# A change to a kernel

A Trainium2 kernel in Tile. Each change is traced through the code before it is run; then its result is given, and at the end why.

## The inputs

From the reference program:

~~~python
D_MODEL = 1024
BATCH = 1
SEQ = 512
DEPTH = 2
MEM_LEN = 256
HEAD_DIM = 64
N_CONV_GROUPS = 6
CONV_CH = N_CONV_GROUPS * HEAD_DIM
CONV_WIDTH = 31
N_Q_HEADS = 6
N_KV_HEADS = 2
SWA_Q = N_Q_HEADS * HEAD_DIM
SWA_KV = N_KV_HEADS * HEAD_DIM
WINDOW = 128
BLOCK = 128
N_MEM_HEADS = 4
MEM_W = N_MEM_HEADS * HEAD_DIM
D_MIX = CONV_CH + SWA_Q + MEM_W
D_IN = 2 * CONV_CH + SWA_Q + 2 * SWA_KV + MEM_W
D_FF = 2816
ROPE_THETA = 10000.0
EPS = 1e-6
kernel_name = "hymba_style_conformer_swa_memory_macaron"
_drawn_inputs = setup_inputs
def setup_inputs(seed: int = 0) -> dict:
    key = jax.random.key(seed)
    ks = iter(jax.random.split(key, 32))
    f32 = jnp.float32
    def w(shape, fan_in):
        return jax.random.normal(next(ks), shape, f32) * (fan_in ** -0.5)
    def gain(shape):
        return 1.0 + 0.02 * jax.random.normal(next(ks), shape, f32)
    def bias(shape):
        return 0.02 * jax.random.normal(next(ks), shape, f32)
    L = DEPTH
    x = jax.random.normal(next(ks), (BATCH, SEQ, D_MODEL), f32)
    mem = jax.random.normal(next(ks), (BATCH, MEM_LEN, D_MODEL), f32)
    positions = jnp.broadcast_to(jnp.arange(SEQ, dtype=jnp.int32)[None, :], (BATCH, SEQ))
    return {
        "x": x,
        "mem": mem,
        "positions": positions,
        "ffn1_norm": gain((L, D_MODEL)),
        "ffn1_w1": w((L, D_MODEL, D_FF), D_MODEL),
        "ffn1_w3": w((L, D_MODEL, D_FF), D_MODEL),
        "ffn1_w2": w((L, D_FF, D_MODEL), D_FF),
        "mix_norm": gain((L, D_MODEL)),
        "w_in": w((L, D_MODEL, D_IN), D_MODEL),
        "conv_w": w((L, CONV_WIDTH, CONV_CH), CONV_WIDTH),
        "conv_b": bias((L, CONV_CH)),
        "conv_ln_g": gain((L, CONV_CH)),
        "conv_ln_b": bias((L, CONV_CH)),
        "swa_q_norm": gain((L, HEAD_DIM)),
        "swa_k_norm": gain((L, HEAD_DIM)),
        "swa_sinks": jax.random.normal(next(ks), (L, N_Q_HEADS), f32),
        "mem_norm": gain((L, D_MODEL)),
        "w_mem_kv": w((L, D_MODEL, 2 * MEM_W), D_MODEL),
        "mem_q_norm": gain((L, HEAD_DIM)),
        "mem_k_norm": gain((L, HEAD_DIM)),
        "w_out": w((L, D_MIX, D_MODEL), D_MIX),
        "ffn2_norm": gain((L, D_MODEL)),
        "ffn2_w1": w((L, D_MODEL, D_FF), D_MODEL),
        "ffn2_w3": w((L, D_MODEL, D_FF), D_MODEL),
        "ffn2_w2": w((L, D_FF, D_MODEL), D_FF),
        "final_norm": gain((L, D_MODEL)),
    }
def setup_inputs(seed=0):
    import zlib
    import numpy as np
    out = dict(_drawn_inputs(seed))
    spreads = {}
    factors = {'ffn1_norm': 4.298,
     'mix_norm': 4.484,
     'conv_ln_g': 4.572,
     'conv_ln_b': 5.1,
     'swa_q_norm': 8.0,
     'swa_k_norm': 8.0,
     'swa_sinks': 27.8,
     'mem_norm': 8.0,
     'mem_q_norm': 8.0,
     'mem_k_norm': 8.0,
     'ffn2_norm': 5.182,
     'conv_b': 2.765}
    for name, (base, spread) in spreads.items():
        noise = np.random.default_rng([zlib.crc32(name.encode()), seed]).standard_normal(out[name].shape)
        drawn = base * np.exp(spread * noise) if base else spread * noise
        out[name] = __import__('jax').numpy.asarray(drawn.astype(out[name].dtype))
    for name, factor in factors.items():
        out[name] = (out[name] * factor).astype(out[name].dtype)
    return out
~~~

## The kernel

This version passes the check below. Parts that the changes do not touch are left out, as marked.

~~~python
import math
from contextlib import ExitStack, nullcontext
import numpy as np
import concourse.bass as bass
import concourse.tile as tile
from concourse import mybir
from concourse._compat import with_exitstack
F32 = mybir.dt.float32
F32R = mybir.dt.float32r
I32 = mybir.dt.int32
AF = mybir.ActivationFunctionType
ALU = mybir.AluOpType
AX = mybir.AxisListType
ALL = slice(None)
P = 128
D = 1024
S = 512
L = 2
MEM = 256
KD = D // P
NT = S // P
FF = 2816
NF = FF // P
QUARTERS = ((0, 6), (6, 6), (12, 6), (18, 4))
CC = 3
TAPS = 31
PAD = TAPS - 1
CCH = 384
NH = 6
NM = 4
HD = 64
EPS = 1e-6
NEG = -1e30
HEADS = (0, 3, 1, 4, 2, 5)
N_FFN1, N_MIX, N_FFN2, N_FIN, N_MEM = range(5)
UNIT = 1024
NC_SMALL = CC * TAPS + 3 * CC
ROW = 4 * HD + NH
PI2 = 2.0 * math.pi
MAGIC = 12582912.0
ORDER = "c00 c01 c10 c11 q0 q1 q2 q3 Q0 c20 Q1 c21 Q2 v0 v1 Q3 g0 V1 v2 v3 a t s"
ALONE = 13
EARLY = 59
LATER = (1, 3, 3, 3, 1, 2, 2, 1, 1, 2)
def cut(v, bits):
    m, e = math.frexp(v)
    return math.ldexp(math.floor(m * 2**bits), e - bits)
def parts(v):
    a = cut(v, 12)
    b = cut(v - a, 12)
    return a, b, float(np.float32(v - a - b))
@with_exitstack
def trunk(ctx: ExitStack, tc: tile.TileContext, xT, memT, pos, w1a, w3a, w2a, w1b, w3b, w2b,
          wconv, wqk, wvm, wmem, wout, gains, small, rows, consts, out):
    nc = tc.nc
    V, G, A, T = nc.vector, nc.gpsimd, nc.scalar, nc.tensor
    const = ctx.enter_context(tc.tile_pool(name="const", bufs=1))
    res = ctx.enter_context(tc.tile_pool(name="res", bufs=1))
    wst = ctx.enter_context(tc.tile_pool(name="wst", bufs=4))
    gp = ctx.enter_context(tc.tile_pool(name="gp", bufs=4))
    tmp = ctx.enter_context(tc.tile_pool(name="tmp", bufs=4))
    sml = ctx.enter_context(tc.tile_pool(name="sml", bufs=4))
    ps_mm = ctx.enter_context(tc.tile_pool(name="ps_mm", bufs=3, space=bass.MemoryType.PSUM))
    ps_ax = ctx.enter_context(tc.tile_pool(name="ps_ax", bufs=2, space=bass.MemoryType.PSUM))
    turn, tail, hold = [0], [None], {}
    def queued():
        return tc.issue_after(tail[0].ins)
    def mm():
        turn[0] += 1
        return bank([P, S], "mm" if turn[0] % 4 else "cf")
    def bank(shape, tag):
        if tag == "mm":
            return ps_mm.tile(shape, F32, tag=tag, name=tag)
        return ps_ax.tile(shape, F32, tag=tag, name=tag, bufs=1 if tag == "cf" else 2)
    def tm(name, tag="t", bufs=None):
        return tmp.tile([P, S], F32, tag=tag, name=name, **({"bufs": bufs} if bufs else {}))
    def sm(n, name, tag="s", bufs=9):
        return sml.tile([P, 8], F32, tag=tag, name=name, bufs=bufs)[:, 0:n]
    def raw_tile(src, cols):
        raw = wst.tile([P, UNIT], F32, tag="raw", name="raw", bufs=3)
        nc.sync.dma_start(raw[:, 0:cols], src)
        return raw
    h = res.tile([P, KD, S], F32, name="h")
    gn = const.tile([P, L, 5, KD], F32, name="gn")
    nc.sync.dma_start(gn, gains)
    first = []
    for w in (w1a, w3a):
        first.append(wst.tile([P, UNIT], F32, tag="raw", name="raw", bufs=3))
# ... lines 89 to 95 left out
    cst = const.tile([P, P + 256 + 32], F32, name="cst")
# ... lines 97 to 100 left out
    par = const.tile([P, L, NC_SMALL], F32, name="par")
    nc.sync.dma_start(par, small)
    rw = const.tile([P, L, ROW], F32, name="rw")
    nc.sync.dma_start(rw, rows)
    posi = const.tile([P, NT], I32, name="posi")
    nc.sync.dma_start(posi, pos)
    onesq = const.tile([P, P], F32, name="onesq")
    V.memset(onesq, 1.0)
    nhalf = const.tile([P, 8], F32, name="nhalf")
    V.memset(nhalf, -0.5)
    ypad = const.tile([P, CC, PAD + S], F32, name="ypad")
    G.memset(ypad[:, :, 0:PAD], 0.0)
    onec = onesq[:, 0:1]
    A.activation(sm(1, "silu"), onec, AF.Silu)
    nsink = const.tile([P, L, NH], F32, name="nsink")
    V.tensor_scalar(out=nsink, in0=rw[:, :, 4 * HD : 4 * HD + NH], scalar1=-1.0, scalar2=None, op0=ALU.mult)
    def split(hi, lo, x, on):
        a = A.activation(hi, x, AF.Copy)
        return a, on.tensor_tensor(out=lo, in0=x, in1=hi.bitcast(F32), op=ALU.subtract)
    def split_by_dma(hi, lo, x, src):
        A.activation(hi, x, AF.Copy)
        A.activation(lo, x, AF.Copy, scale=-1.0)
        G.dma_start(lo, src, accum_op=ALU.add)
    def split_scaled(hi, lo, x, col):
        a = A.activation(hi, x, AF.Copy, scale=col)
        V.scalar_tensor_tensor(out=lo, in0=x, scalar=col, in1=hi.bitcast(F32), op0=ALU.mult, op1=ALU.subtract)
        return a
    def pair():
        return (wst.tile([P, UNIT], F32R, tag="whi", name="whi"), wst.tile([P, UNIT], F32R, tag="wlo", name="wlo"))
    def weights(src, cols, on, own=None):
        hi, lo = own or pair()
        if first:
            raw = first.pop(0)
            for c in halves:
                split(hi[:, c], lo[:, c], raw[:, c], V)
            return hi, lo
        raw = raw_tile(src, cols)
        if on is G:
            split_by_dma(hi[:, 0:cols], lo[:, 0:cols], raw[:, 0:cols], src)
        else:
            split(hi[:, 0:cols], lo[:, 0:cols], raw[:, 0:cols], on)
        return hi, lo
    def mm3(ps, a, b, first, last, **more):
        T.matmul(ps, a[0], b[0], start=first, stop=False, **more)
        T.matmul(ps, a[0], b[1], start=False, stop=False, **more)
        tail[0] = T.matmul(ps, a[1], b[0], start=False, stop=last, **more)
    def at(p, *idx):
        return tuple(x[idx] for x in p)
    def blk(k, n=P):
        return slice(k * n, (k + 1) * n)
    def project(ps, w, x, ks=range(KD)):
        for k in ks:
            mm3(ps, at(w, ALL, blk(k)), at(x, ALL, k, ALL), k == 0, k == KD - 1)
    def rsq(v, n, r=None):
        r = sm(n, f"rsq{n}") if r is None else r
        rsq.at = G.tensor_tensor(out=r, in0=v, in1=nhalf[:, 0:n], op=ALU.pow)
        return r
    def col_sums(st, tag="cf"):
        ss = bank([P, 4], tag)
        for i, x in enumerate(st.sums):
            for t in range(st.n // P):
                tail[0] = T.matmul(ss[:, t : t + 1], x[:, blk(t)], onec, start=i == t == 0, stop=i == len(st.sums) - 1, skip_group_check=True)
        return ss
    def rms_cols(st, width, tag="cf", out=None):
        ss, n = col_sums(st, tag), st.n // P
        v = sm(n, f"ms{n}")
        st.ms = V.tensor_scalar(out=v, in0=ss[:, 0:n], scalar1=1.0 / width, scalar2=EPS, op0=ALU.mult, op1=ALU.add)
        return rsq(v, n, out)
    def spread(r):
        pr = bank([P, S], "pt")
        for t in range(NT):
            tail[0] = T.matmul(pr[:, blk(t)], r[:, t : t + 1].to_broadcast([P, P]), ident, start=True, stop=True)
        return pr
    def kept(pr, tag, on=A):
        R = res.tile([P, S], F32, tag=tag, name=tag)
        if on is A:
            kept.at = A.activation(R, pr, AF.Copy)
        else:
            on.tensor_copy(R, pr)
        return R
    class Stat:
        def __init__(self, tag, n=S, on=None):
            self.sums, self.tag, self.n, self.on = [], tag, n, on
        def square(self, out, src, scale):
            if self.on:
                return self.on.tensor_tensor(out=out, in0=src, in1=src, op=ALU.mult)
            return A.activation(out, src, AF.Square, scale=scale)
        def add(self, src, scale=1.0, last=False):
            if not self.sums:
                self.sums.append(res.tile([P, S], F32, tag=self.tag, name=self.tag)[:, 0 : self.n])
                self.at = self.square(self.sums[0], src, scale)
                return
            sq = tm("sq", "sq", 2)[:, 0 : self.n]
            self.at = self.square(sq, src, scale)
            if last:
                self.sums.append(sq)
            else:
                V.tensor_tensor(out=self.sums[0], in0=self.sums[0], in1=sq, op=ALU.add)
    def operand():
        return (res.tile([P, KD, S], F32R, tag="xhi", name="xhi"), res.tile([P, KD, S], F32R, tag="xlo", name="xlo"))
    class Next:
        def __init__(self, gain, *stats):
            self.x, self.gain, self.stats = operand(), gain, stats
        def __call__(self, d):
            self.at = split_scaled(self.x[0][:, d, :], self.x[1][:, d, :], h[:, d, :], self.gain[:, d : d + 1])
            for s, scale in self.stats:
                s.add(h[:, d, :], 1.0 if scale is None else scale[:, d : d + 1])
    QW = 512
    QT = 256
    PLAIN = 4
    def normed(gain, R):
        n = [gp.tile([P, 2, S], F32, tag=("ghi", "glo")[i % 2], name="n") for i in range(KD // 2)]
        for k in range(KD):
            V.scalar_tensor_tensor(out=n[k // 2][:, k % 2], in0=h[:, k, :], scalar=gain[:, k : k + 1], in1=R, op0=ALU.mult, op1=ALU.mult)
        return n
    class Seven:
        def __init__(self, n):
            self.n = n
            self.m = {}
        def quarter(self, half, i, t):
            return self.n[2 * half + i][:, :, blk(t, QT)]
        def first(self):
            near = (res.tile([P, 3, 4, QT], F32R, tag="nsh", name="mh"), res.tile([P, 3, 4, QT], F32R, tag="nsl", name="ml"))
            for i, j in enumerate((1, 2, 6)):
                self.m[j] = at(near, ALL, i)
            self.plain(1, 0, 0)
            self.plain(2, 1, 0)
            f = self.sum((0, 1), (1, 1), ALU.subtract)
            self.sum(f, (0, 0), ALU.subtract, f)
            self.cut(6, f)
        def sum(self, a, b, op, out=None):
            out = tmp.tile([P, UNIT], F32, tag="g", name="msum", bufs=2) if out is None else out
            for i in range(2):
                z = out[:, blk(i, 512)].rearrange("p (k t) -> p k t", k=2)
                V.tensor_tensor(out=z, in0=self.quarter(a[0], i, a[1]) if isinstance(a, tuple) else z, in1=self.quarter(b[0], i, b[1]), op=op)
            return out
        def plain(self, j, half, t):
            for i in range(2):
                hi, lo = at(self.m[j], ALL, blk(i, 2))
                split(hi, lo, self.quarter(half, i, t), V)
        def cut(self, j, f):
            hi, lo = (x.rearrange("p k t -> p (k t)") for x in self.m[j])
            split(hi, lo, f, V)
        def rest(self):
            far = tuple(x.rearrange("p k (u t) -> p (k u) t", t=QT) for x in operand())
            for i, j in enumerate((3, 5, 7, 4)):
                self.m[j] = at(far, ALL, blk(i, 4))
            self.plain(3, 1, 1)
            self.cut(5, self.sum((0, 0), (0, 1), ALU.subtract))
            f = self.sum((1, 1), (0, 1), ALU.subtract)
            self.cut(7, f)
            self.sum(f, (0, 0), ALU.add, f)
            self.sum(f, (1, 0), ALU.subtract, f)
            self.cut(4, f)
    def gated_pair():
        return (gp.tile([P, 2, S], F32R, tag="ghi", name="ghi"), gp.tile([P, 2, S], F32R, tag="glo", name="glo"))
    def gated():
        p = gated_pair()
        return [at(p, ALL, i, ALL) for i in range(2)]
    def unit(x):
        p = pair()
        split(p[0], p[1], x, V)
        return p
    def up_pair(l, w13, f, M):
        raw = [raw_tile(w13[i][l, f], D) for i in range(2)]
        X = []
        for i in range(2):
            x = wst.tile([P, UNIT], F32, tag="aux", name="wsum", bufs=3)
# ... lines 269 to 271 left out
        z = wst.tile([P, UNIT], F32, tag="raw", name="raw", bufs=3)
# ... lines 273 to 276 left out
        x0, x1 = blk(0, QT), blk(1, QT)
        def product(ps, w, half, j, first=False):
            for k in range(4):
                mm3(ps, at(w, ALL, blk(4 * half + k)), at(M.m[j], ALL, k), first and k == 0, k == 3, skip_group_check=True)
        u, g = (tmp.tile([P, 2, S], F32, tag=t, name=t, bufs=n) for t, n in (("u", 1), ("g", 2)))
        part = [tm("part", "sq", 2) for _ in range(2)]
        to = (u, g)
        def add(out, a, b):
            V.tensor_tensor(out=out, in0=a, in1=b, op=ALU.add)
        for i in range(2):
            w = unit(raw[i])
            product(xy[i][:, x0], w, 0, 1, first=True)
            product(xy[i][:, x1], w, 1, 2)
            A.activation(part[i], xy[i], AF.Copy)
# ... lines 291 to 293 left out
        for i in range(2):
            w = unit(raw[i])
            product(xy[i][:, x0], w, 0, 6)
            A.activation(part[i][:, x1], xy[i][:, x0], AF.Copy)
            product(zv[i][:, x0], w, 1, 3, first=True)
        for i in range(2):
            w = unit(X[i])
# ... lines 301 to 308 left out
        out = gated()
        for n, sign in enumerate((1.0, -1.0)):
            A.activation(u[:, n], u[:, n], AF.Silu, scale=sign)
        M.gated = V.tensor_tensor(out=g, in0=g, in1=u, op=ALU.mult)
        for n, sign in enumerate((1.0, -1.0)):
            hi, lo = out[n]
            A.activation(hi, g[:, n], AF.Copy, scale=sign)
            V.scalar_tensor_tensor(out=lo, in0=g[:, n], scalar=sign, in1=hi.bitcast(F32), op0=ALU.mult, op1=ALU.subtract)
        return out
    def ffn(l, w13, w2, x, sums, factors, last, at_product, aside=None, closing=None):
        def up(f, i):
            ps = bank([P, S], "po" if 2 * f + i in (3, 4) else "mm")
            with ExitStack() as held:
                for o in hold.get(2 * f + i, ()):
                    held.enter_context(tc.issue_after(o.ins))
                w = weights(w13[i][l, f], 1024, V if f == 0 or f < 3 and l == 0 and w13[0] is w1a else G)
            project(ps, w, x)
            return ps
        def gate(pp, R, u, g, hi, lo):
            V.tensor_tensor(out=u, in0=pp[0], in1=R, op=ALU.mult)
            A.activation(u, u, AF.Silu)
            V.tensor_tensor(out=g, in0=pp[1], in1=R, op=ALU.mult)
            V.tensor_tensor(out=g, in0=g, in1=u, op=ALU.mult)
            split(hi, lo, g, V)
        g, products = {}, []
        for f in range(0, PLAIN, 2):
            g[f], g[f + 1] = gated()
        if first:
            w = [weights(None, 1024, V) for _ in range(2)]
            products = [bank([P, S], "mm") for _ in range(2)]
            for k in range(KD):
                for i in range(2):
                    mm3(products[i], at(w[i], ALL, blk(k)), at(x, ALL, k, ALL), k == 0, k == KD - 1)
        while len(products) < at_product:
            products.append(up(len(products) // 2, len(products) % 2))
        with queued():
            r = sums()
        with queued():
            products.append(up(at_product // 2, at_product % 2))
        with queued():
            gain, R, after = factors(r)
        M = Seven(normed(gain, R))
        with queued():
            for f in range(0, PLAIN, 2):
                u, v = (tmp.tile([P, 2, S], F32, tag=t, name=t, bufs=n) for t, n in (("u", 1), ("g", 2)))
                for j in range(2):
                    while len(products) < 2 * (f + j) + 2:
                        products.append(up(len(products) // 2, len(products) % 2))
                    gate(products[2 * (f + j) :], R, u[:, j], v[:, j], *g[f + j])
                if not f:
                    M.first()
        M.rest()
        hold.clear()
        for q, (f0, nf) in enumerate(QUARTERS):
            ahead = 2 if q + 1 < len(QUARTERS) else 0
            for f in range(f0, f0 + nf + ahead, 2):
                if f not in g:
                    g[f], g[f + 1] = up_pair(l, w13, f, M)
                    if f == PLAIN:
# ... lines 368 to 370 left out
            def begin(d):
                w = weights(w2[l, d, :, f0 * P : (f0 + nf) * P], nf * P, V)
                ps = bank([P, S], "mm")
                for j in range(nf - 2):
                    mm3(ps, at(w, ALL, blk(j)), g[f0 + j], j == 0, False)
                begun.append((ps, w))
            for d in range(KD if ahead or not closing else KD - 2):
                while len(begun) < (d + 1 if ahead or d else 3):
                    with nullcontext() if ahead or d else queued():
                        begin(len(begun))
                ps, w = begun[d]
                for j in range(nf - 2, nf):
                    mm3(ps, at(w, ALL, blk(j)), g[f0 + j], False, j == nf - 1)
                if not q and rescale:
                    with tc.issue_after((added if d else M.gated).ins):
                        rescale(d)
# ... lines 387 to 394 left out
    cs = const.tile([P, NT, 32], F32, name="cs")
    sn = const.tile([P, NT, 32], F32, name="sn")
    def rope_tables():
        n = [P, NT, 32]
        w1, w2 = (ypad[:, c, PAD:] for c in range(2))
        a, a1, a0, k, r, q, z, ang = (x[:, blk(i)].rearrange("p (t e) -> p t e", t=NT) for x in (w1, w2) for i in range(4))
        def rnd(dst, src, mul):
            V.tensor_scalar(out=dst, in0=src, scalar1=mul, scalar2=MAGIC, op0=ALU.mult, op1=ALU.add)
            V.tensor_scalar(out=dst, in0=dst, scalar1=-MAGIC, scalar2=None, op0=ALU.add)
        def mad(dst, x, c, y):
            V.scalar_tensor_tensor(out=dst, in0=x, scalar=c, in1=y, op0=ALU.mult, op1=ALU.add)
# ... lines 406 to 408 left out
        C = parts(PI2)
# ... lines 410 to 416 left out
        for x, unit in ((a0, 4096.0), (a1, 4096.0 * 1024.0)):
            Q = parts(math.fmod(unit, PI2))
# ... lines 419 to 426 left out
        def fold(dst, shift):
            V.tensor_scalar(out=dst, in0=r, scalar1=shift, scalar2=None, op0=ALU.add)
            rnd(k, dst, 1.0 / PI2)
            for c in C:
                mad(dst, k, -c, dst)
            V.tensor_scalar(out=dst, in0=dst, scalar1=3.1415925, scalar2=-3.1415925, op0=ALU.min, op1=ALU.max)
# ... lines 433 to 436 left out
    mT = res.tile([P, 2, MEM], F32, name="mT")
    mvn = res.tile([P, 2, NM, HD + 1], F32, name="mvn")
    G.memset(mvn[:, :, :, HD : HD + 1], 1.0)
    maskr = res.tile([P, P + 256], F32R, name="maskr")
# ... lines 441 to 443 left out
    rmem = const.tile([P, 2], F32, name="rmem")
    def heads(x):
        return x.rearrange("p (h e) -> p h e", e=HD)
    def head_scale(ps, col, n, out=None):
        sq = tm("hsq", "sq", 2)[:, 0 : n * HD]
        A.activation(sq, ps, AF.Square, scale=col)
        ss, v = sm(n, f"hs{n}"), sm(n, f"hv{n}")
        V.tensor_reduce(out=ss, in_=heads(sq), axis=AX.X, op=ALU.add)
        V.tensor_scalar(out=v, in0=ss, scalar1=1.0 / HD, scalar2=EPS, op0=ALU.mult, op1=ALU.add)
        if out is None:
            return rsq(v, n)
        G.tensor_tensor(out=out, in0=v, in1=nhalf[:, 0:n], op=ALU.pow)
    def per_head(x, r, n):
        V.tensor_tensor(out=heads(x), in0=heads(x), in1=r.unsqueeze(2).to_broadcast([P, n, HD]), op=ALU.mult)
    def row(l, i):
        return rw[:, l, i * HD : (i + 1) * HD]
    cg = res.tile([P, NT, 2, 2, 32], F32, name="cg")
    sg = res.tile([P, NT, 2, 2, 32], F32, name="sg")
    gmem = const.tile([P, HD], F32, name="gmem")
    def tables(l):
        n = [P, NT, 2, 32]
        for i in range(2):
            g = row(l, i).rearrange("p (s e) -> p s e", s=2)
            V.tensor_tensor(out=cg[:, :, i], in0=cs.unsqueeze(2).to_broadcast(n), in1=g.unsqueeze(1).to_broadcast(n), op=ALU.mult)
            for half, sign in ((0, -1.0), (1, 1.0)):
                V.scalar_tensor_tensor(out=sg[:, :, i, half], in0=sn, scalar=sign,
                                       in1=g[:, 1 - half : 2 - half, :].to_broadcast([P, NT, 32]), op0=ALU.mult, op1=ALU.mult)
        V.tensor_tensor(out=gmem, in0=row(l, 2), in1=row(l, 3), op=ALU.mult)
    def to_columns(dst, src, n, tag="pt"):
        pt = bank([P, n, P], tag)
        for c in range(n):
            tail[0] = T.transpose(pt[:, c, :], src[:, blk(c)], ident)
        if dst is not None:
            A.activation(dst, pt[:, 0 : dst.shape[1], :], AF.Copy)
        return pt
    def memory(l):
        st = Stat("st", MEM) if l == 0 else None
# ... lines 481 to 497 left out
            V.tensor_copy(rmem, rms_cols(st, D, "mm"))
# ... lines 499 to 506 left out
    def prepare(l, after):
        with tc.issue_after(after.ins):
            if l == 0:
                rope_tables()
            tables(l)
        memory(l)
    def mixer(l, x, st, last):
        o = CC * TAPS
        conv_w = par[:, l, 0:o].rearrange("p (c j) -> p c j", c=CC)
        conv_b, ln_g, ln_b = (par[:, l, o + i * CC : o + (i + 1) * CC] for i in range(3))
        sink = rw[:, l, 4 * HD : 4 * HD + NH]
        here = res.tile([P, 3 * 1024], F32, tag="nsh", name="here")
        there = res.tile([P, 3 * 1024], F32, tag="nsl", name="there")
        qT = here[:, 0:1536].rearrange("p (c s) -> p c s", c=CC)
        kT = here[:, 1536:2048]
        vn = here[:, 2048 : 2048 + NT * 2 * (HD + 1)].rearrange("p (t i e) -> p t i e", t=NT, i=2)
        qmT = there[:, 0:1024].rearrange("p (i s) -> p i s", i=2)
        cv = there[:, 1024:2560].rearrange("p (c s) -> p c s", c=CC)
        G.memset(vn[:, :, :, HD : HD + 1], 1.0)
        scratch = [wst.tile([P, UNIT], F32, tag="aux", name=f"aux{i}", bufs=3) for i in range(3)]
        uu = tmp.tile([P, 2, S], F32, tag="u", name="uu", bufs=1)
        query = [tmp.tile([P, 2, S], F32, tag="g", name="query", bufs=2) for _ in range(2)]
        third = tm("pr", "pr", 1)
        rings = {"pr": [uu[:, 0], uu[:, 1], third], "ptb": [scratch[0][:, blk(i, S)] for i in range(2)],
                 "yn": [scratch[1][:, blk(i, CCH)] for i in range(2)], "cv": [scratch[2][:, blk(i, S)] for i in range(2)]}
        def ring(name):
            r = rings[name]
            r.append(r.pop(0))
            return r[-1]
        R, rc = None, const.tile([P, NT], F32, tag="rc", name="rc")
        ww = {}
        def spare():
            return tuple(z.rearrange("p i s -> p (i s)") for z in gated_pair())
        biased, raised, ended, turning = {}, {}, [], []
        def conv_half(c, i):
            nonlocal R
            ps = mm()
            with tc.issue_after((opened[0] if c == 2 else st.ms if i else st.at).ins) if c else nullcontext():
                w = weights(wconv[l, c, i], 1024, V if c < 2 else G)
            if (c, i) == (0, 1):
                with queued():
                    project(ps, w, x, range(5))
                with queued():
                    R = kept(spread(rc), "R", V)
                with queued():
                    project(ps, w, x, range(5, KD))
            else:
                with queued():
                    project(ps, w, x)
            if c == i == 0:
                with queued():
                    rms_cols(st, D, out=rc)
            halves.append((c, i, ps))
            while halves and R is not None:
                gate(*halves.pop(0))
        halves, opened = [], []
        def gate(c, i, ps):
            u = ypad[:, c, PAD:]
            if not i:
                V.tensor_tensor(out=u, in0=ps, in1=R, op=ALU.mult)
                return
            s = ring("cv")
            V.tensor_tensor(out=s, in0=ps, in1=R, op=ALU.mult)
            opened.append(A.activation(s, s, AF.Sigmoid))
            V.tensor_tensor(out=u, in0=u, in1=s, op=ALU.mult)
        rq = const.tile([P, NT, 8], F32, tag="rq", name="rq")
        rm = const.tile([P, NT, NM], F32, tag="rm", name="rm")
        def queries(t):
            if not t:
                ww["q"] = []
                for i in range(4):
                    with tc.issue_after((opened[0] if i == 3 else st.ms).ins):
                        ww["q"].append(weights(wqk[l, i], 1024, V if i < 2 else G, spare()))
            ps = mm()
            with queued():
                for k in range(KD):
                    mm3(ps, at(x, ALL, k, blk(t)), at(ww["q"][k // 2], ALL, blk(k % 2, 512)), k == 0, k == KD - 1)
            q, q2 = query[t // 2][:, t % 2], uu[:, t % 2]
            A.activation(q, ps, AF.Copy, scale=rc[:, t : t + 1])
            head_scale(ps, rc[:, t : t + 1], 8, rq[:, t, :])
            qv, q2v = (z.rearrange("p (h s e) -> p h s e", s=2, e=32) for z in (q, q2))
            for i, (h0, n) in enumerate(((0, NH), (NH, 2))):
                for half in range(2):
                    G.tensor_tensor(out=q2v[:, h0 : h0 + n, half, :], in0=qv[:, h0 : h0 + n, 1 - half, :],
                                    in1=sg[:, t, i, half].unsqueeze(1).to_broadcast([P, n, 32]), op=ALU.mult)
            for i, (h0, n) in enumerate(((0, NH), (NH, 2))):
                z = heads(q)[:, h0 : h0 + n, :]
                V.tensor_tensor(out=z, in0=z, in1=cg[:, t, i].rearrange("p s e -> p (s e)").unsqueeze(1).to_broadcast([P, n, HD]),
                                op=ALU.mult)
            V.tensor_tensor(out=q, in0=q, in1=q2, op=ALU.add)
            per_head(q[:, CCH:], rq[:, t, NH:], 2)
        keyed = []
        def query_columns(t):
            with queued():
                pt = to_columns(qT[:, :, blk(t)], query[t // 2][:, t % 2], 4)
            keyed.append(A.activation(kT[:, blk(t)], pt[:, CC, :], AF.Copy, scale=HD**-0.5))
        def memory_query(t):
            return (scratch[0] if t < 2 else query[0][:, 0])[:, blk(t % 2, 256)]
# ... lines 605 to 617 left out
        def value_columns(t):
            with queued():
                to_columns(qmT[:, :, blk(t)], memory_query(t), 2)
        yy, y, sunk = [], [], []
        nmw, esw = (const.tile([P, NT, 2, CC], F32, tag=t, name=t) for t in ("nmw", "esw"))
        nmr = const.tile([P, NT, 2, 2], F32, tag="nmr", name="nmr")
        by_half = lambda z: z.rearrange("p (c i) -> p i c", i=2)
        sinks, nsinks = by_half(sink), by_half(nsink[:, l, :])
        def scored(kind, pairs):
            n = len(pairs)
            b, c = pairs[0]
            W = P if kind == "w" and not b else 2 * P
# ... lines 630 to 664 left out
        def powers(kind, b, c, scores, W):
            pr = ring("pr").rearrange("p (i k) -> p i k", i=2)
            nm, rr = (nmw, rq) if kind == "w" else (nmr, rm)
            for i in range(2):
                n = 2 * c + i
                raised[kind, b, c] = A.activation(pr[:, i, 0:W], scores[i], AF.Exp, bias=nm[:, b, i, c : c + 1], scale=rr[:, b, n : n + 1])
            return pr
        def turned(pr, W):
            nk = W // P
            pt = bank([P, 2, 2, P], "pt")
            with queued():
                for i in range(2):
                    for j in range(nk):
                        tail[0] = T.transpose(pt[:, i, j, :], pr[:, i, blk(j)], ident)
            ptb = ring("ptb").rearrange("p (i j q) -> p i j q", i=2, j=2)
            A.activation(ptb[:, :, 0:nk, :], pt[:, :, 0:nk, :], AF.Copy)
            return ptb, nk
        def weighted(kind, b, c, ptb, nk, po):
            with queued():
                for i in range(2):
                    for j in range(nk):
                        v = vn[:, b - nk + 1 + j, i, :] if kind == "w" else mvn[:, j, 2 * c + i, :]
                        tail[0] = T.matmul(po[:, 2 * c + i, :], ptb[:, i, j, :], v, start=(j == 0), stop=(j == nk - 1))
        def scaled(kind, b, po):
            n = NH if kind == "w" else NM
            rd = sm(n, f"rd{n}", "a", 4)
# ... lines 691 to 699 left out
            return z
        def attended(kind, b, z, tag="pt"):
            n = CC if kind == "w" else 2
            pt = bank([P, n, P], tag)
# ... lines 704 to 713 left out
        GROUPS = (("r", (0, 0), (0, 1)), ("r", (1, 0), (1, 1)), ("w", (0, 0), (0, 1), (0, 2)), ("w", (1, 0), (1, 1)), ("w", (2, 0), (2, 1)),
                  ("w", (1, 2), (2, 2)), ("r", (2, 0), (2, 1)), ("r", (3, 0), (3, 1)), ("w", (3, 0), (3, 1)), ("w", (3, 2)))
        begun = {}
        def begin(n):
            begun[n] = scored(GROUPS[n][0], GROUPS[n][1:])
        def attention():
# ... lines 720 to 723 left out
            def close():
                nonlocal late
                if late is None:
                    return
                kind, b, c, *x = late
                late = None
                if (kind, b) not in po:
                    po[kind, b] = bank([P, NH if kind == "w" else NM, HD + 1], "po")
                weighted(kind, b, c, *x, po[kind, b])
                left[kind, b] -= 1
                if not left[kind, b]:
                    done.append((kind, b, scaled(kind, b, po[kind, b])))
            for d in range(4):
                with tc.issue_after(keyed[2].ins):
                    out_weights(d)
            for tag in ("xhi", "xlo"):
                staged.append(res.tile([P, KD * S], F32, tag=tag, name="raw"))
            for d in range(4, KD):
                nc.sync.dma_start(staged[0][:, blk(d - 4, 640)], wout[l, d, :, CCH:])
            for d in range(KD):
                nc.sync.dma_start(staged[1][:, blk(d, CCH)], wout[l, d, :, 0:CCH])
            yy.extend([gated_pair() for _ in range(KD // 2)][::-1])
            y.extend(at(p, ALL, i, ALL) for p in yy for i in range(2))
            for n, (kind, *pairs) in enumerate(GROUPS):
                ready = list(done)
                done.clear()
                final = n + 1 == len(GROUPS)
                for z, (b, c) in enumerate(pairs):
                    pr = powers(kind, b, c, [ps[:, z, :] for ps in begun[n][0]], begun[n][1])
                    if z == len(pairs) - 1 and n + 2 < len(GROUPS):
                        begin(n + 2)
                    x = turned(pr, begun[n][1])
                    if final:
                        while ready:
                            attended(*ready.pop(0), "mm")
                    close()
                    late = (kind, b, c, *x)
                    if n in (1, 2) and not z:
                        value_columns(n + 1)
                for r in ready:
                    attended(*r, "mm" if n + 2 == len(GROUPS) else "pt")
            close()
            out_rows(0, MEMORY)
            out_rows(1, MEMORY)
            for r in done:
                attended(*r)
            out_rows(2, MEMORY)
            for d in range(4):
                out_rows(d, (*MEMORY, *OWN) if d > 2 else OWN)
                out_weights(d + 4)
            out_rows(4, (*MEMORY, *OWN))
        OWN, MEMORY = range(CC), range(CC, 5)
        oo, out_w, staged, summed, later = [], [], [], [], []
        def out_weights(d):
            if d < 4:
                out_w.append(weights(wout[l, d, :, CCH:], 640, G))
                return
            out_w.append(at(pair(), ALL, slice(0, 640)))
            later.append(split(*out_w[d], staged[0][:, blk(d - 4, 640)], V)[0])
        def out_rows(d, rows):
            if d == len(oo):
                oo.append(bank([P, S], ("mm", "mm", "mm", "po", "po", "cf", "pt", "pt")[d]))
            with queued():
                for n in rows:
                    mm3(oo[d], at(out_w[d], ALL, blk(n)), y[CC + n], n == CC, False)
        def tap(c, j):
            if not j:
                V.tensor_scalar(out=cv[:, c, :], in0=ypad[:, c, 0:S], scalar1=conv_w[:, c, 0:1], scalar2=conv_b[:, c : c + 1],
                                op0=ALU.mult, op1=ALU.add)
                return
            V.scalar_tensor_tensor(out=cv[:, c, :], in0=ypad[:, c, j : j + S], scalar=conv_w[:, c, j : j + 1],
                                   in1=cv[:, c, :], op0=ALU.mult, op1=ALU.add)
        def taps():
            turns = [(c, j) for c in (0,) for j in range(ALONE)]
# ... lines 798 to 801 left out
            turns += [(2, j) for j in range(ALONE, TAPS)]
            for n, (c, j) in enumerate(turns):
                n -= EARLY
                group = sum(n >= sum(LATER[:g]) for g in range(1, len(LATER) + 1))
                m = n - sum(LATER)
                behind = biased[group] if m < 0 else (ended[-2], turning[-4][1], *[ended[-1]] * 3)[m] if m < 5 else turning[-1][1]
                with tc.issue_after(behind.ins) if n >= 0 else nullcontext():
                    tap(c, j)
        swished = []
        def swish():
            s1 = ring("cv")
            with tc.issue_after(sunk[-1].ins):
                G.tensor_tensor(out=s1, in0=cv[:, 0, :], in1=cv[:, 1, :], op=ALU.add)
            summed.append(G.tensor_tensor(out=s1, in0=s1, in1=cv[:, 2, :], op=ALU.add))
            pm = bank([P, S], "pt")
            with queued():
                tail[0] = T.matmul(pm, onesq, s1, start=True, stop=True)
            st = Stat("st")
            for c in range(CC):
                V.scalar_tensor_tensor(out=cv[:, c, :], in0=pm, scalar=-1.0 / CCH, in1=cv[:, c, :], op0=ALU.mult, op1=ALU.add)
                st.add(cv[:, c, :], last=c == CC - 1)
            out_rows(5, (*MEMORY, *OWN))
            with queued():
                r = rms_cols(st, CCH, "pt")
            with tc.issue_after(st.at.ins):
                A.activation(sm(1, "silu"), onec, AF.Silu)
            out_rows(6, MEMORY)
            with queued():
                RL = kept(spread(r), "RL")
            out_rows(6, OWN)
            for c in range(CC):
                s = third if c == 2 else ring("cv")
                V.tensor_tensor(out=s, in0=cv[:, c, :], in1=RL, op=ALU.mult)
                A.activation(s, s, AF.Silu, scale=ln_g[:, c : c + 1], bias=ln_b[:, c : c + 1])
                swished.append(split(y[c][0], y[c][1], s, V))
            hold.update({i: swished[2] for i in range(3)})
            out_rows(7, (*MEMORY, *OWN))
        for step in ORDER.split():
            f = {"c": conv_half, "q": queries, "Q": query_columns, "v": values, "V": value_columns, "g": begin, "a": attention,
                 "t": taps, "s": swish}[step[0]]
            f(*map(int, step[1:]))
        more = res.tile([P, 4, 2 * CCH], F32R, tag="nsh", name="whi")
        ours = [[tmp.tile([P, UNIT], F32R, tag="g", name="whi", bufs=2)[:, 0 : 2 * CCH] for _ in range(2)],
                [wst.tile([P, UNIT], F32R, tag="aux", name="whi", bufs=3)[:, 0 : 2 * CCH] for _ in range(2)],
                [more[:, 0], more[:, 1]], [more[:, 2], more[:, 3]]]
        for i, own in enumerate(ours):
            raw = staged[1][:, blk(i, 2 * CCH)]
            with tc.issue_after((later[1] if i > 1 else turning[-1][0]).ins):
                A.activation(own[0], raw, AF.Copy)
                A.activation(own[1], raw, AF.Copy, scale=-1.0)
            with tc.issue_after((rsq.at if i > 1 else summed[0]).ins):
                for j in range(2):
                    G.dma_start(own[1][:, blk(j, CCH)], wout[l, 2 * i + j, :, 0:CCH], accum_op=ALU.add)
        for d in range(KD):
            w = at(ours[d // 2], ALL, blk(d % 2, CCH))
            with queued():
                for n in range(CC):
                    mm3(oo[d], at(w, ALL, blk(n)), y[n], False, n == CC - 1)
            V.tensor_tensor(out=h[:, d, :], in0=oo[d], in1=h[:, d, :], op=ALU.add)
            last(d)
            if d == KD - 1:
                hold[3] = (nxt.stats[0][0].at,)
    st = Stat("st")
    nxt = Next(gn[:, 0, N_FFN1])
    for d in range(KD):
        nxt(d)
        st.add(h[:, d, :], last=d == KD - 1)
    def stages(st, gain):
        def factors(r):
            return gain, kept(spread(r), "R"), lambda: None
        return lambda: rms_cols(st, D), factors
    for l in range(L):
        x, new = nxt.x, Stat("st")
        nxt = None
        def into(gain, *stats):
            def last(d):
                nonlocal nxt
                if d == 0:
                    nxt = Next(gain, *stats)
                nxt(d)
            return last
        if l == 0:
            sums, factors = stages(st, gn[:, l, N_FFN1])
        st = new
        ffn(l, (w1a, w3a), w2a, x, sums, factors, into(gn[:, l, N_MIX], (st, None)), 2, lambda after: prepare(l, after))
        before, st = st, Stat("st")
        mixer(l, nxt.x, before, into(gn[:, l, N_FFN2], (st, None)))
        sums, factors = stages(st, gn[:, l, N_FFN2])
        st, fin = Stat("st"), gn[:, l, N_FIN]
        if l + 1 < L:
            st2 = Stat("RL")
            gg = const.tile([P, KD], F32, name="gg")
            V.tensor_tensor(out=gg, in0=fin, in1=gn[:, l + 1, N_FFN1, :], op=ALU.mult)
            ffn(l, (w1b, w3b), w2b, nxt.x, sums, factors, into(gg, (st, None), (st2, fin)), 1)
            def sums(st=st, st2=st2):
                rf = rms_cols(st, D)
                ss = col_sums(st2)
                v, r2 = sm(NT, "v2"), sm(NT, "r2")
                V.tensor_tensor(out=v, in0=rf, in1=rf, op=ALU.mult)
                V.tensor_tensor(out=v, in0=ss, in1=v, op=ALU.mult)
                V.tensor_scalar(out=v, in0=v, scalar1=1.0 / D, scalar2=EPS, op0=ALU.mult, op1=ALU.add)
                V.tensor_tensor(out=r2, in0=rsq(v, NT), in1=rf, op=ALU.mult)
                return rf, r2
            def factors(r, gg=gg, fin=fin):
                R = kept(spread(r[1]), "R")
                def after():
                    RF = kept(spread(r[0]), "RL")
                    return lambda d: V.scalar_tensor_tensor(out=h[:, d, :], in0=h[:, d, :], scalar=fin[:, d : d + 1], in1=RF,
                                                            op0=ALU.mult, op1=ALU.mult)
                return gg, R, after
        else:
            def closing(l, f0, nf, g, w):
                half = [blk(i, QT) for i in range(2)]
                kept_sq, ss = {}, {}
                def products(d, i):
                    ps = bank([P, S], "po" if i == 0 else "mm")[:, 0:QT]
                    with queued():
                        for j in range(nf):
                            mm3(ps, at(w[d - 6], ALL, blk(j)), at(g[f0 + j], ALL, half[i]), j == 0, j == nf - 1)
                    z = h[:, d, half[i]]
                    done = V.scalar_tensor_tensor(out=z, in0=ps, scalar=0.5, in1=z, op0=ALU.mult, op1=ALU.add)
                    sq = tm("sq", "sq", 2)[:, 0:QT]
                    A.activation(sq, z, AF.Square)
                    if d < KD - 1:
                        V.tensor_tensor(out=st.sums[0][:, half[i]], in0=st.sums[0][:, half[i]], in1=sq, op=ALU.add)
                    else:
                        kept_sq[i] = sq
                    return done
                def columns(i):
                    ss[i] = bank([P, 4], "cf")
                    with queued():
                        for n, x in enumerate((st.sums[0][:, half[i]], kept_sq[i])):
                            for t in range(QT // P):
                                tail[0] = T.matmul(ss[i][:, t : t + 1], x[:, blk(t)], onec, start=n == t == 0, stop=n == 1,
                                                   skip_group_check=True)
                    v = sm(QT // P, "msh")
                    mean = V.tensor_scalar(out=v, in0=ss[i][:, 0 : QT // P], scalar1=1.0 / D, scalar2=EPS, op0=ALU.mult, op1=ALU.add)
                    return rsq(v, QT // P), mean
                def spread_half(r):
                    pr = bank([P, QT], "pt")
                    with queued():
                        for t in range(QT // P):
                            tail[0] = T.matmul(pr[:, blk(t)], r[:, t : t + 1].to_broadcast([P, P]), ident, start=True, stop=True)
                    return pr
                def scaling(i, pr, ds):
                    for d in ds:
                        z = h[:, d, half[i]]
                        V.scalar_tensor_tensor(out=z, in0=z, scalar=fin[:, d : d + 1], in1=pr, op0=ALU.mult, op1=ALU.mult)
                        if d % 2:
                            nc.sync.dma_start(out[:, d - 1 : d + 1, half[i]], h[:, d - 1 : d + 1, half[i]])
# ... lines 952 to 980 left out
    def rows2(m):
        n = m.shape[-1]
        return m.reshape(L, 4, 2, P, n).transpose(0, 1, 3, 2, 4).reshape(L, 4, P, 2 * n)
# ... lines 984 to 1002 left out
def kernel(**inputs):
    import concourse.bacc as bacc
    from concourse.bass_utils import run_bass_kernel_spmd
    nc = bacc.Bacc("TRN2", target_bir_lowering=False, num_devices=1)
    laid = _laid_out(inputs)
    args = {n: nc.dram_tensor(f"in_{n}", a.shape, mybir.dt.from_np(a.dtype), kind="ExternalInput").ap() for n, a in laid.items()}
    out = nc.dram_tensor("out_0", (P, KD, S), F32, kind="ExternalOutput").ap()
    with tile.TileContext(nc, schedule_with_timeline_sim=True) as tc:
        trunk(tc, out=out, **args)
    r = run_bass_kernel_spmd(nc, [{f"in_{n}": a for n, a in laid.items()}], core_ids=[0])
    got = r.results[0]["out_0"]
    return np.ascontiguousarray(got.transpose(2, 1, 0)).reshape(1, S, D)
~~~

## The check

Each version is built for the chip and then run in the instruction-level simulator with its race detector on. The run must end, and the outputs must be finite and agree with the reference within bounds. A version can fail by a data race, a semaphore race, a deadlock, NaN or inf, wrong values, a read of memory that it has not written, or a refusal by the build. The simulator fills memory that was never written with NaN and refuses most reads of bytes that still belong to an earlier tile. Tile gives a tile its slot at its first write; tiles of one tag take their slots in the order in which the code first writes them, while other ready work may be reordered; a deadlock over slots is found when the kernel is built.

## Change 1, to the kernel above

~~~diff
--- before.py
+++ after.py
@@ -161,13 +161,25 @@
             for t in range(st.n // P):
                 tail[0] = T.matmul(ss[:, t : t + 1], x[:, blk(t)], onec, start=i == t == 0, stop=i == len(st.sums) - 1, skip_group_check=True)
         return ss
-    def rms_cols(st, width, tag="cf", out=None):
-        ss, n = col_sums(st, tag), st.n // P
+    def pieces(st, tag="cf"):
+        ss = []
+        def piece(t):
+            def go():
+                if not ss:
+                    ss.append(bank([P, 4], tag))
+                with queued():
+                    for i, x in enumerate(st.sums):
+                        tail[0] = T.matmul(ss[0][:, t : t + 1], x[:, blk(t)], onec, start=i == t == 0, stop=i == len(st.sums) - 1,
+                                           skip_group_check=True)
+            return go
+        return ss, [piece(t) for t in range(st.n // P)]
+    def rms_cols(st, width, tag="cf", out=None, ss=None):
+        ss, n = col_sums(st, tag) if ss is None else ss[0], st.n // P
         v = sm(n, f"ms{n}")
         st.ms = V.tensor_scalar(out=v, in0=ss[:, 0:n], scalar1=1.0 / width, scalar2=EPS, op0=ALU.mult, op1=ALU.add)
         return rsq(v, n, out)
-    def spread(r):
-        pr = bank([P, S], "pt")
+    def spread(r, tag="pt"):
+        pr = bank([P, S], tag)
         for t in range(NT):
             tail[0] = T.matmul(pr[:, blk(t)], r[:, t : t + 1].to_broadcast([P, P]), ident, start=True, stop=True)
         return pr
@@ -316,13 +328,20 @@
             V.scalar_tensor_tensor(out=lo, in0=g[:, n], scalar=sign, in1=hi.bitcast(F32), op0=ALU.mult, op1=ALU.subtract)
         return out
     def ffn(l, w13, w2, x, sums, factors, last, at_product, aside=None, closing=None):
-        def up(f, i):
+        def up(f, i, among=()):
             ps = bank([P, S], "po" if 2 * f + i in (3, 4) else "mm")
             with ExitStack() as held:
                 for o in hold.get(2 * f + i, ()):
                     held.enter_context(tc.issue_after(o.ins))
                 w = weights(w13[i][l, f], 1024, V if f == 0 or f < 3 and l == 0 and w13[0] is w1a else G)
-            project(ps, w, x)
+            if not among:
+                project(ps, w, x)
+                return ps
+            for k in range(KD):
+                with queued():
+                    project(ps, w, x, [k])
+                for go in among[2 * k : 2 * k + 2]:
+                    go()
             return ps
         def gate(pp, R, u, g, hi, lo):
             V.tensor_tensor(out=u, in0=pp[0], in1=R, op=ALU.mult)
@@ -341,10 +360,9 @@
                     mm3(products[i], at(w[i], ALL, blk(k)), at(x, ALL, k, ALL), k == 0, k == KD - 1)
         while len(products) < at_product:
             products.append(up(len(products) // 2, len(products) % 2))
-        with queued():
-            r = sums()
-        with queued():
-            products.append(up(at_product // 2, at_product % 2))
+        among, sums = sums()
+        products.append(up(at_product // 2, at_product % 2, among))
+        r = sums()
         with queued():
             gain, R, after = factors(r)
         M = Seven(normed(gain, R))
@@ -544,18 +562,22 @@
             with tc.issue_after((opened[0] if c == 2 else st.ms if i else st.at).ins) if c else nullcontext():
                 w = weights(wconv[l, c, i], 1024, V if c < 2 else G)
             if (c, i) == (0, 1):
+                ss, among = pieces(st)
+                for k in range(2):
+                    with queued():
+                        project(ps, w, x, [k])
+                    for go in among[2 * k : 2 * k + 2]:
+                        go()
+                rms_cols(st, D, out=rc, ss=ss)
                 with queued():
-                    project(ps, w, x, range(5))
+                    project(ps, w, x, range(2, 6))
                 with queued():
                     R = kept(spread(rc), "R", V)
                 with queued():
-                    project(ps, w, x, range(5, KD))
+                    project(ps, w, x, range(6, KD))
             else:
                 with queued():
                     project(ps, w, x)
-            if c == i == 0:
-                with queued():
-                    rms_cols(st, D, out=rc)
             halves.append((c, i, ps))
             while halves and R is not None:
                 gate(*halves.pop(0))
@@ -771,7 +793,7 @@
             for d in range(4):
                 out_rows(d, (*MEMORY, *OWN) if d > 2 else OWN)
                 out_weights(d + 4)
-            out_rows(4, (*MEMORY, *OWN))
+            out_rows(4, (*MEMORY, OWN[0]))
         OWN, MEMORY = range(CC), range(CC, 5)
         oo, out_w, staged, summed, later = [], [], [], [], []
         def out_weights(d):
@@ -782,7 +804,7 @@
             later.append(split(*out_w[d], staged[0][:, blk(d - 4, 640)], V)[0])
         def out_rows(d, rows):
             if d == len(oo):
-                oo.append(bank([P, S], ("mm", "mm", "mm", "po", "po", "cf", "pt", "pt")[d]))
+                oo.append(bank([P, S], ("mm", "mm", "mm", "po", "po", "pt", "pt", "cf")[d]))
             with queued():
                 for n in rows:
                     mm3(oo[d], at(out_w[d], ALL, blk(n)), y[CC + n], n == CC, False)
@@ -813,21 +835,25 @@
             with tc.issue_after(sunk[-1].ins):
                 G.tensor_tensor(out=s1, in0=cv[:, 0, :], in1=cv[:, 1, :], op=ALU.add)
             summed.append(G.tensor_tensor(out=s1, in0=s1, in1=cv[:, 2, :], op=ALU.add))
-            pm = bank([P, S], "pt")
+            pm = bank([P, S], "cf")
             with queued():
                 tail[0] = T.matmul(pm, onesq, s1, start=True, stop=True)
             st = Stat("st")
             for c in range(CC):
                 V.scalar_tensor_tensor(out=cv[:, c, :], in0=pm, scalar=-1.0 / CCH, in1=cv[:, c, :], op0=ALU.mult, op1=ALU.add)
-                st.add(cv[:, c, :], last=c == CC - 1)
-            out_rows(5, (*MEMORY, *OWN))
-            with queued():
-                r = rms_cols(st, CCH, "pt")
+                st.add(cv[:, c, :])
+            out_rows(4, OWN[1:])
+            ss, among = pieces(st)
+            for rows, at_ in (((*MEMORY, *OWN[:2]), among[:2]), (OWN[2:], among[2:])):
+                out_rows(5, rows)
+                for go in at_:
+                    go()
+            r = rms_cols(st, CCH, ss=ss)
             with tc.issue_after(st.at.ins):
                 A.activation(sm(1, "silu"), onec, AF.Silu)
             out_rows(6, MEMORY)
             with queued():
-                RL = kept(spread(r), "RL")
+                RL = kept(spread(r, "cf"), "RL")
             out_rows(6, OWN)
             for c in range(CC):
                 s = third if c == 2 else ring("cv")
@@ -852,11 +878,12 @@
             with tc.issue_after((rsq.at if i > 1 else summed[0]).ins):
                 for j in range(2):
                     G.dma_start(own[1][:, blk(j, CCH)], wout[l, 2 * i + j, :, 0:CCH], accum_op=ALU.add)
-        for d in range(KD):
-            w = at(ours[d // 2], ALL, blk(d % 2, CCH))
+        near = ((0, 0), (1, 0), (2, 0), (0, 1), (0, 2), (1, 1), (1, 2), (2, 1), (2, 2))
+        for d, n in (*near, *((d, n) for d in range(3, KD) for n in range(CC))):
             with queued():
-                for n in range(CC):
-                    mm3(oo[d], at(w, ALL, blk(n)), y[n], False, n == CC - 1)
+                mm3(oo[d], at(ours[d // 2], ALL, slice(d % 2 * CCH + n * P, d % 2 * CCH + n * P + P)), y[n], False, n == CC - 1)
+            if n < CC - 1:
+                continue
             V.tensor_tensor(out=h[:, d, :], in0=oo[d], in1=h[:, d, :], op=ALU.add)
             last(d)
             if d == KD - 1:
@@ -865,11 +892,14 @@
     nxt = Next(gn[:, 0, N_FFN1])
     for d in range(KD):
         nxt(d)
-        st.add(h[:, d, :], last=d == KD - 1)
+        st.add(h[:, d, :])
     def stages(st, gain):
         def factors(r):
             return gain, kept(spread(r), "R"), lambda: None
-        return lambda: rms_cols(st, D), factors
+        def sums():
+            ss, among = pieces(st)
+            return among, lambda: rms_cols(st, D, ss=ss)
+        return sums, factors
     for l in range(L):
         x, new = nxt.x, Stat("st")
         nxt = None
@@ -894,8 +924,10 @@
             V.tensor_tensor(out=gg, in0=fin, in1=gn[:, l + 1, N_FFN1, :], op=ALU.mult)
             ffn(l, (w1b, w3b), w2b, nxt.x, sums, factors, into(gg, (st, None), (st2, fin)), 1)
             def sums(st=st, st2=st2):
-                rf = rms_cols(st, D)
-                ss = col_sums(st2)
+                (s1, a1), (s2, a2) = pieces(st), pieces(st2, "pt")
+                return a1 + a2, lambda: both(st, s1, s2)
+            def both(st, s1, s2):
+                rf, ss = rms_cols(st, D, ss=s1), s2[0]
                 v, r2 = sm(NT, "v2"), sm(NT, "r2")
                 V.tensor_tensor(out=v, in0=rf, in1=rf, op=ALU.mult)
                 V.tensor_tensor(out=v, in0=ss, in1=v, op=ALU.mult)
~~~

### Trace

1. The hunks, in order.
- `pieces(st, tag)` builds a `bank([P, 4], tag)` lazily and gives one closure per 128 columns. `rms_cols` gains `ss=`, and `spread` gains `tag`.
- `up` gains `among`: one k of the product, then up to two closures.
- `ffn` takes `among, sums = sums()`, runs the closures inside product `at_product`, then calls `sums()`.
- `conv_half`: the sum of squares moves from the end of (0, 0) into (0, 1), between k steps. `rms_cols` follows k=1, `spread` follows k=5.
- `attention`: `out_rows(4, ...)` leaves rows 1 and 2 for later.
- `out_rows` bank tags for d=5,6,7 become pt, pt, cf.
- `swish`: `pm`, the sums and `spread` use cf. The stat is a single tile.
- Closing products of the mixer: an interleaved order over d=0..2.
- The initial stat drops `last=True`; `stages` and the layer-1 `sums` return the closures.

2. `pieces`, accumulation bits. The old loop had i outside t; the new one has t outside i. `start=i == t == 0` fires once, at piece(0), i=0, and clears the bits of the whole bank. Piece(0), i=1 adds to column 0. Piece(1), i=0 finds its column's bit clear and overwrites; i=1 adds. The Trainium skill's PSUM page states exactly this for a matmul without `first_mm`. With one entry in `sums`, each column is written once. Product matmuls with their own `start` are interleaved, but `ps` is another live tile in another bank, so its clear does not reach `ss`. Closed.

3. `pieces`, late binding. `ss` is an empty list until the first closure runs; `rms_cols(..., ss=ss)` reads `ss[0]` afterwards. In `up`, four closures run at k=0 and k=1; eight for the layer-1 sums run at k=0..3. All run before `r = sums()`. `go` reads `st.sums` at that time, after the last `add`. `both` is defined at l=0 and still exists when l=1 calls it. `st`, `s1` and `s2` are passed as values. Closed.

4. `ffn` banks. With `at_product` 2, products 0, 1 and 2 take the three mm banks. `ss` takes cf and the second `ss` takes pt. Indices 3 and 4 take po. Before the second FFN the last cf tile is `oo[7]`, read by the residual add at d=7 before the FFN code. `spread` then takes the other pt bank. No wait closes a loop here.

5. `conv_half(0, 1)`: which bank does `ps` have? `mm()` does `turn[0] += 1` and returns `bank([P, S], "mm" if turn[0] % 4 else "cf")`. Tag cf has `bufs=1`. The new code then opens a cf tile through `pieces(st)` while `ps` is unfinished. The question is whether the counter can be a multiple of four at c01.

6. Consequence if `ps` is cf. `project(ps, w, x, [0])` writes `ps`, so it holds the only cf slot. Then `among[0]` calls `bank([P, 4], "cf")`, whose first write needs that slot. The slot is released only after the last reader of `ps`, `gate(0, 1, ps)`, which reads `R`. `R` is `kept(spread(rc), "R", V)`, and `rc` comes from `rms_cols(..., ss=ss)`. The sum therefore waits for `ps`, and `ps` waits for the sum. That is a certain cycle. In the old code the sum was taken at the end of c00, before c01's first write, and its cf tile was free once `st.ms` had read it, so cf at c01 was harmless there.

7. Count the turns. Visible calls per layer: six in `conv_half` (c00..c21) and four in `queries`. `values` runs four times, so it adds a multiple of four if each call takes the same number. Let m be the calls in `memory`, whose lines are partly left out. `scored` and `up_pair` are also partly left out. The two score tiles per group over ten groups, if taken through `mm()`, would be 20, a multiple of four. The four accumulators per `up_pair`, if taken so, are also a multiple of four. Modulo four each layer adds 10+m.
- Layer 0: c00 is m+1, c01 is m+2.
- Layer 1: c00 is 10+2m+1, c01 is 10+2m+2 = 12+2m.

8. Values of m. With m=0: layer 0 c01 is turn 2, mm; layer 1 c01 is 12 modulo four, which is 0, so cf. With one `mm()` per `values` this is turn 16. With m=2: layer 0 c01 is turn 4, so cf at once. For every even m, 12+2m is a multiple of four, so layer 1 c01 is cf. m=3 would put layer-0 c00 on cf in the old code, with its own sum in cf behind it, which cannot be since that code passes. Only m=1 modulo four avoids the cycle. The memory has `MEM = 256`, two tiles of 128 rows, and key and value columns of 256 each. An even number of calls, or none, is the natural fit, but the deciding lines are left out.

9. Other readers of `st.ms` and `st.at`. c10 waits behind `st.at`, and c11 behind `st.ms`. `st.ms` is now set inside c01, before c11. Closed.

10. `swish` and cf. `pm`, then `ss`, then the spread tile, then `oo[7]` take cf in that order. `pm` is last read by the third centring op, before the stat is complete. `ss` is read by the mean. The spread tile is read by `kept`. `out_rows(7, ...)` comes after. `oo[5]` and `oo[6]` hold both pt banks, and nothing in `swish` now asks for pt. Closed.

11. `out_rows(4)` in parts: the first call issues n=3, 4, 0 with start at n=3; the second issues n=1, 2. `OWN[1:]` of a range is a range. d=5 issues 3, 4, 0, 1 and later 2. Each row is added once.

12. Closing order `near`: d=0 gets n=0, 1, 2 and ends at (0, 2); d=1 ends at (1, 2), d=2 at (2, 2). `last(0)` is first, so `Next` exists for the rest. The slice `d % 2 * CCH + n * P` equals the old block. The adds stay in d order. Closed.

13. Dropping `last=True` only folds the last square into `sums[0]` on the Vector engine. The values stay the same up to rounding.

14. Weighing: one serious fault remains. cf with one slot is requested while c01's product may hold it. For any even number of `mm()` calls in the hidden `memory` it occurs in layer 0 or layer 1 on every schedule. Everything else closes. The forecast is a slot deadlock found at build, with doubt resting on the hidden counts.

Verdict before the run: it deadlocks (chance of passing: 30 in 100).

### Result

The version passed the check.

## Why change 1 passed

A near version deadlocked:

~~~text
DeadlockException: Deadlock detected!
Tile raw_5415 (needed by I-5416, InstDMACopy from kernel.py::81) is waiting for a slot of tag 'raw' (without tag= or offset=, a tile's tag is its name) of pool 'wst' (bufs=3); all of that tag's slots are held by raw_5285, raw_5316, raw_5383.
Tile wsum_5635 (needed by I-5636, InstDMACopy from kernel.py::281) is waiting for a slot of tag 'aux' of pool 'wst' (bufs=3); all of that tag's slots are held by aux2_3744, whi_5137, whi_5138.
[cut]
~~~

From that version to this one:

~~~diff
--- before.py
+++ after.py
@@ -179,6 +179,6 @@
         st.ms = V.tensor_scalar(out=v, in0=ss[:, 0:n], scalar1=1.0 / width, scalar2=EPS, op0=ALU.mult, op1=ALU.add)
         return rsq(v, n, out)
-    def spread(r):
-        pr = bank([P, S], "pt")
+    def spread(r, tag="pt"):
+        pr = bank([P, S], tag)
         for t in range(NT):
             tail[0] = T.matmul(pr[:, blk(t)], r[:, t : t + 1].to_broadcast([P, P]), ident, start=True, stop=True)
@@ -854,5 +854,5 @@
             out_rows(6, MEMORY)
             with queued():
-                RL = kept(spread(r), "RL")
+                RL = kept(spread(r, "cf"), "RL")
             out_rows(6, OWN)
             for c in range(CC):
~~~

The easiest break is the `swish` chain. Tag `pt` has two slots and `cf` one. `out_rows(5, rows)` and `out_rows(6, MEMORY)` first write `oo[5]` and `oo[6]`, which now take both `pt` slots. They stay live until `V.tensor_tensor(out=h[:, d, :], in0=oo[d], ...)`. That add needs the products with `y[n]`, which need `RL`, which needs the spread tile.

The near version left the spread at `bank([P, S], "pt")`, a third `pt` tile after two that cannot be freed before it: a cycle. `RL = kept(spread(r, "cf"), "RL")` breaks it. `pm` is done after the third centring op, and the sums after `st.ms`. The spread tile ends at `kept`, and only then does `oo[7]` take `cf`.

The part of the message that is shown names the backlog and not the `pt` wait; the rest is cut: `whi_5137` and `whi_5138` hold `aux`, and very likely are `ours[1]`, read by the closing products that never run. The next block's `wsum_5635` waits for their tag, and `raw_5415` waits for three earlier `raw` tiles. The two versions differ only in this tag.

That slots are given at first write comes from the check's description; that a slot comes free only after the tile's last reader is taken as in the trace; the bank counts come from the code. The near version yields no program for a chip.

The trace in hindsight. Steps 5 to 8 and 14 carried the wrong forecast. The cycle in step 6 is valid only if `ps` of c01 is a `cf` tile. Step 8 chose that case by calling an even number of `mm()` calls in `memory` "the natural fit", with the calls in `values`, `scored` and `up_pair` also assumed. No printed line gives that parity, and `rms_cols(st, D, "mm")` shows that `memory` also reaches `mm` banks without `mm()`. The step's own exception, m = 1 modulo four, was left open, and step 14 built its forecast on even counts that no printed line gives.

The pass shows that this cycle does not occur; whether m is 1, or the assumed totals are off, no run shows. "Turn 16" in step 8 also omits the 20 score calls and the four calls per `up_pair` that step 7 assumed; with the score calls alone it is turn 36, and the `up_pair` calls add a multiple of four, so the remainder is unchanged. If `up_pair` takes its calls as step 7 assumed, the "turn 2" and "turn 4" of layer 0 are right only modulo four.

Step 10 visited the place that really decides and closed it correctly with the `cf` order and the two `pt` banks held by `oo[5]` and `oo[6]`. Step 14 then gave it no weight.

To carry over. When accumulators are moved between PSUM tags, list for each tag the tiles still live at every new first write and, if they hold all of the tag's slots, check that at least one of them does not wait for the tile being opened. A cycle that depends on an uncounted rotation such as `turn[0] % 4` is a possibility, not a finding.
